# A change to a kernel

A Trainium2 kernel in Tile. Each change is traced through the code before it is run; then its result is given, and at the end why.

## The inputs

From the reference program:

~~~python
D_MODEL = 2048
BATCH = 1
SEQ = 256
DEPTH = 2
CHUNK = 64
Q_BLOCK = 128
N_A = DEPTH // 2
N_B = DEPTH - N_A
PLE_DIM = 256
RMS_EPS = 1e-6
NEG_INF = -1e30
SB_HEAD_DIM = 128
SB_HEADS = D_MODEL // SB_HEAD_DIM
SB_WIDTH = SB_HEADS * SB_HEAD_DIM
QK_NOPE_DIM = 128
QK_ROPE_DIM = 64
V_HEAD_DIM = 128
MLA_HEADS = D_MODEL // V_HEAD_DIM
Q_LORA_RANK = D_MODEL // 4
KV_LORA_RANK = D_MODEL // 4
MLA_WIDTH = MLA_HEADS * V_HEAD_DIM
QK_HEAD_DIM = QK_NOPE_DIM + QK_ROPE_DIM
ROPE_THETA = 10000.0
DEPTH_2 = 1
N_META = 16
MIX_WIDTH = D_MODEL
GLA_WIDTH = MIX_WIDTH // 2
POOL_WIDTH = MIX_WIDTH - GLA_WIDTH
GLA_HEADS = 4
GLA_DV = GLA_WIDTH // GLA_HEADS
GLA_DK = GLA_DV // 2
GLA_KW = GLA_HEADS * GLA_DK
GATE_RANK = 16
GATE_TAU = 16.0
POOL_WINDOWS = (2, 4, 8, 16)
POOL_GROUPS = len(POOL_WINDOWS)
POOL_GC = POOL_WIDTH // POOL_GROUPS
D_FF = 4 * D_MODEL
EPS = 1e-6
D_IN = 2 * GLA_KW + 2 * GLA_WIDTH + GATE_RANK + POOL_WIDTH
_drawn_inputs = setup_inputs
def setup_inputs(seed=0):
    out = dict(first_inputs(seed))
    for name, value in second_inputs(seed + 1).items():
        if name != "x":
            out[name + "_2"] = value
    return out
def setup_inputs(seed=0):
    import zlib
    import numpy as np
    out = dict(_drawn_inputs(seed))
    spreads = {}
    factors = {'norm1_w_2': 5.315,
     'gate_b_2': 6.104,
     'gla_norm_w_2': 8.0,
     'norm2_w_2': 14.298,
     'final_norm_w_2': 7.708,
     'pool_scale_2': 3.217}
    for name, (base, spread) in spreads.items():
        noise = np.random.default_rng([zlib.crc32(name.encode()), seed]).standard_normal(out[name].shape)
        drawn = base * np.exp(spread * noise) if base else spread * noise
        out[name] = __import__('jax').numpy.asarray(drawn.astype(out[name].dtype))
    for name, factor in factors.items():
        out[name] = (out[name] * factor).astype(out[name].dtype)
    return out
~~~

## The kernel

This version passes the check below. Parts that the changes do not touch are left out, as marked.

~~~python
from collections import deque
from contextlib import ExitStack
import numpy as np
import concourse.bass as bass
import concourse.tile as tile
from concourse import mybir
from concourse._compat import with_exitstack
F32 = mybir.dt.float32
F32R = mybir.dt.float32r
U32 = mybir.dt.uint32
AF = mybir.ActivationFunctionType
ALU = mybir.AluOpType
AX = mybir.AxisListType
PSUM = bass.MemoryType.PSUM
P = 128
T = 256
D = 2048
NC = D // P
H = 16
META = 16
T2 = T + META
CH = 64
EPS = 1e-6
NEG = -1e30
WB = 5
RB = 4
LAG = 3
G_PRE0, G_POST0, G_KV, G_PRE1, G_POST1, G_N1, G_N2, G_FW = (16 * i for i in range(8))
G_KVL, G_QL, G_GN, G_PS, G_GB, G_ME, G_MO, G_EPS = 128, 132, 136, 138, 146, 150, 151, 152
NG = 154
C_ID, C_TRI, C_STR, C_GLA, C_ONE, C_COS, C_SIN = 0, 128, 256, 384, 512, 640, 896
NCONST = 1152
GATES_A = {13: (), 14: (), 15: (13, 14, 15)}
BLOCKS_C = [("cl", 0)]
for _h in range(4):
    BLOCKS_C += [("ck", _h), ("cqq", _h), ("cv", 2 * _h), ("cv", 2 * _h + 1), ("cr", 2 * _h), ("cr", 2 * _h + 1)]
BLOCKS_C += [("cp", _n) for _n in range(8)]
GATES_B = (1, 3, 4, 6, 8, 10, 12, 16)
def halves(blocks):
    o = [(name, n, k) for k in range(2) for name, n in blocks[:4]]
    return o + [(name, n, k) for name, n in blocks[4:] for k in range(2)]
def plan():
    o = []
    for g in range(4):
        o += [("av", g, t) for t in range(8)]
        for h in range(4 * g, 4 * g + 4):
            o += [("aq", h, 0), ("aq", h, 1), ("ak", h, 0), ("ak", h, 1)]
            for n in GATES_A.get(h, (h,)):
                o += [("ag", n, 0), ("ag", n, 1)]
    def residual(wo, pp, pg):
        r = halves([(wo, n) for n in range(16)])
        r += [(pp, t, 0) for t in range(4)]
        r += [(pg, n, k) for k in range(2) for n in range(2)]
        r += [(pg, n, k) for n in range(2, 16) for k in range(2)]
        return r
    o += residual("oa", "pp0", "pg0")
    o += halves([("dkv", n) for n in range(5)] + [("cq", n) for n in range(4)])
    o += [("uv", g, t) for g in range(2) for t in range(2)]
    for j in range(8):
        if j in (4, 6):
            o += [("uv", j // 2, 0), ("uv", j // 2, 1)]
        o += [("uq", j, 0), ("uk", j, 0)]
        if j % 2 == 0:
            o += [("ur", j // 2, 0)]
        o += [("bg", n, k) for n in range(GATES_B[j - 1] if j else 0, GATES_B[j]) for k in range(2)]
    o += residual("ob", "pp1", "pg1")
    o += halves(BLOCKS_C)
    o += halves([("oc", n) for n in range(16)])
    for g in range(4):
        o += [("m1", 16 * g + n, k) for n in range(16) for k in range(2)]
        o += [("m2", 16 * g + n, k) for n in range(16) for k in range(2)]
    return o
class Kernel:
    def __init__(self, ctx, tc, wstream):
        self.tc, self.nc = tc, tc.nc
        self.wstream = wstream
        self.plan = plan()
        self.n_dma = self.n_split = self.n_taken = self.n_done = 0
        self.low = None
        self.raw, self.tiles, self.held = {}, {}, set()
        self.ng = 0
        self.slots = {}
        self.bg = deque()
        self.wpool = ctx.enter_context(tc.tile_pool(name="w", bufs=1))
        self.main = ctx.enter_context(tc.tile_pool(name="main", bufs=1))
        self.ps = ctx.enter_context(tc.tile_pool(name="ps", bufs=1, space=PSUM))
        self.x = self.main.tile([P, NC, T], F32, tag="x", name="x")
    def load(self):
        r = self.wpool.tile([P, 1024], F32, tag="raw", name="raw", bufs=RB)
        self.nc.sync.dma_start(out=r, in_=self.wstream[self.n_dma])
        self.raw[self.n_dma] = r
        self.n_dma += 1
    def split(self):
        nc = self.nc
        if self.low is not None:
            lo, r, hi = self.low
            nc.vector.tensor_tensor(out=lo, in0=r, in1=hi.bitcast(F32), op=ALU.subtract)
            self.low = None
        elif self.n_split < min(len(self.plan), self.n_done + WB - 1):
            i = self.n_split
            while self.n_dma < min(len(self.plan), i + RB):
                self.load()
            r = self.raw.pop(i)
            hi = self.wpool.tile([P, 1024], F32R, tag="whi", name="whi", bufs=WB)
            lo = self.wpool.tile([P, 1024], F32R, tag="wlo", name="wlo", bufs=WB)
            nc.scalar.activation(out=hi, in_=r, func=AF.Copy)
            self.tiles[i] = (hi, lo)
            self.low = (lo, r, hi)
            self.n_split += 1
    def take(self, *key):
        i = self.n_taken
        assert self.plan[i] == key, (self.plan[i], key)
        self.n_taken += 1
        while i not in self.tiles or (i == self.n_split - 1 and self.low):
            self.split()
        return self.tiles.pop(i)
    def done(self, n=1):
        self.n_done += n
    def add(self, gen):
        self.bg.append([0, gen])
    def step(self):
        for _ in range(len(self.bg)):
            task = self.bg.popleft()
            if task[0] > 0:
                task[0] -= 1
                self.bg.append(task)
                continue
            try:
                task[0] = (next(task[1]) or 1) - 1
                self.bg.append(task)
            except StopIteration:
                pass
    def tick(self):
        if self.low is None:
            self.split()
            self.step()
        else:
            self.step()
            self.split()
    def until(self, ready):
        while not ready():
            self.step()
    def drain(self):
        while self.bg:
            task = self.bg.popleft()
            if next(task[1], self) is not self:
                self.bg.append(task)
    def psum(self, tag, bufs=1):
        return self.ps.tile([P, 512], F32, tag=tag, name=tag, bufs=bufs)
    def bank(self, tag):
        while tag in self.held:
            yield 1
        self.held.add(tag)
        return self.psum(tag)
    def free(self, tag):
        self.held.discard(tag)
    def slot(self, tag, bufs):
        while self.slots.get(tag, 0) >= bufs:
            yield 1
        self.slots[tag] = self.slots.get(tag, 0) + 1
    def unslot(self, *tags):
        for tag in tags:
            self.slots[tag] -= 1
    def gps(self, n=1):
        self.until(lambda: self.ng + n <= 4)
        self.ng += n
        return self.psum("g", 4)
    def gfree(self, n=1):
        self.ng -= n
    def copy(self, out, in_, scale=1.0):
        self.nc.scalar.activation(out=out, in_=in_, func=AF.Copy, scale=scale)
    def tt(self, out, a, b, op):
        self.nc.vector.tensor_tensor(out=out, in0=a, in1=b, op=op)
    def stt(self, out, a, s, b, op0, op1):
        self.nc.vector.scalar_tensor_tensor(out=out, in0=a, scalar=s, in1=b, op0=op0, op1=op1)
    def ev_sum(self, pool, ps, out, scale=1.0):
        t = pool.tile([P, T], F32, tag="ev", name="ev", bufs=3)
        self.copy(t, ps[:, 0:T], scale)
        yield 1
        if scale == 1.0:
            self.tt(out, ps[:, T : 2 * T], t, ALU.add)
        else:
            self.stt(out, ps[:, T : 2 * T], scale, t, ALU.mult, ALU.add)
        self.gfree()
    def high(self, hi, src, gain=1.0):
        self.copy(hi, src, gain)
    def low_part(self, lo, hi, src, gain=None):
        if gain is None:
            self.tt(lo, src, hi.bitcast(F32), ALU.subtract)
        else:
            self.stt(lo, src, gain, hi.bitcast(F32), ALU.mult, ALU.subtract)
    def pair(self, xp, src, gain=None):
        self.high(xp[:, 0], src, 1.0 if gain is None else gain)
        self.low_part(xp[:, 1], xp[:, 0], src, gain)
    def mm(self, ps, lhsT, rhs, start, stop):
        self.nc.tensor.matmul(ps, lhsT, rhs, start=start, stop=stop)
    def half_ws(self, ps, w, chunks, ktot, xp, rows=slice(0, T), w0=0):
        hi, lo = w
        for kk, c in enumerate(chunks):
            s = slice(w0 + kk * P, w0 + (kk + 1) * P)
            self.mm(ps[:, 0 : 2 * T], hi[:, s], xp[:, c, :, rows], c == 0, False)
            self.mm(ps[:, T : 2 * T], lo[:, s], xp[:, c, 0, rows], False, c == ktot - 1)
    def half_ws3(self, ps, w, chunks, ktot, xp, rows, w0=0):
        hi, lo = w
        for kk, c in enumerate(chunks):
            s = slice(w0 + kk * P, w0 + (kk + 1) * P)
            self.mm(ps, hi[:, s], xp[:, c, 0, rows], c == 0, False)
            self.mm(ps, hi[:, s], xp[:, c, 1, rows], False, False)
            self.mm(ps, lo[:, s], xp[:, c, 0, rows], False, c == ktot - 1)
    def half(self, ps, name, n, h, xp, rows, evac):
        w = self.take(name, n, h)
        for q in range(2):
            chunks = range(8 * h + 4 * q, 8 * h + 4 * q + 4)
            if rows is None:
                self.half_ws(ps, w, chunks, NC, xp, w0=512 * q)
            else:
                ps = ps[:, : rows.stop - rows.start]
                self.half_ws3(ps, w, chunks, NC, xp, rows, w0=512 * q)
            if q == 1:
                self.done()
                if h == 1:
                    self.add(evac(ps))
            self.tick()
    def block(self, name, n, xp, evac, rows=None):
        ps = self.gps()
        for h in range(2):
            self.half(ps, name, n, h, xp, rows, evac)
    def blocks(self, items, mid=None):
        pss = [self.gps() for _ in items[:4]]
        for h in range(2):
            if h == 1 and mid is not None:
                mid()
            for (name, n, xp, evac, rows), ps in zip(items, pss):
                self.half(ps, name, n, h, xp, rows, evac)
        for item in items[4:]:
            self.block(*item)
    def accumulate(self, pool, acc, src, first, engine=None):
        if first:
            self.nc.scalar.activation(out=acc, in_=src, func=AF.Square)
            yield 1
        else:
            sq = pool.tile([P, T], F32, tag="sq", name="sq", bufs=2)
            self.nc.scalar.activation(out=sq, in_=src, func=AF.Square)
            yield 1
            (engine or self.nc.vector).tensor_tensor(out=acc, in0=acc, in1=sq, op=ALU.add)
    def rstd(self, pool, out, ssq, inv_n):
        n = out.shape[-1]
        nc = self.nc
        v = pool.tile([P, T2], F32, tag="rv", name="rv", bufs=1)[:, :n]
        a = pool.tile([P, T2], F32, tag="rva", name="rva", bufs=1)[:, :n]
        nc.vector.tensor_scalar(out=v, in0=ssq, scalar1=inv_n, scalar2=EPS, op0=ALU.mult, op1=ALU.add)
        nc.scalar.activation(out=a, in_=v, func=AF.Ln)
        nc.scalar.activation(out=out, in_=a, func=AF.Exp, scale=-0.5)
        yield 1
        self.stt(a, out, -0.5, out, ALU.mult, ALU.mult)
        self.tt(a, a, v, ALU.mult)
        self.stt(out, a, 1.5, out, ALU.add, ALU.mult)
    def norm(self, pool, acc, inv_n, store, wait=2):
        n = acc.shape[-1]
        yield wait
        ps = yield from self.bank("m")
        self.mm(ps[:, :n], self.ones, acc, True, True)
        yield 1
        out = pool.tile([P, n], F32, tag="nrm", name="nrm")
        yield from self.rstd(pool, out, ps[:, :n], inv_n)
        self.free("m")
        store(out)
    def log_terms(self, l, src, bias=0.0):
        nc = self.nc
        nc.scalar.activation(out=l, in_=src, func=AF.Abs, bias=bias)
        nc.scalar.activation(out=l, in_=l, func=AF.Exp, scale=-1.0)
        nc.scalar.activation(out=l, in_=l, func=AF.Ln, bias=1.0)
    def sigmoid(self, pool, z, out):
        l = pool.tile([P, T], F32, tag="sl", name="sl", bufs=2)
        self.log_terms(l, z)
        yield 1
        self.stt(out, z, 0.0, l, ALU.min, ALU.subtract)
        self.nc.scalar.activation(out=out, in_=out, func=AF.Exp)
        yield 1
    def table(self, name="natural_log_exp_and_others"):
        self.nc.scalar.preload_act_table_set(name)
    def residual(self, wo, pp, pg, ogp, pT, gpost, layer, end_prev, write):
        nc, x = self.nc, self.x
        st = ExitStack()
        S = {}
        def open_pool():
            end_prev()
            S["pool"] = pool = st.enter_context(self.tc.tile_pool(name=f"res{layer}", bufs=1, reuse_waits="tile"))
            S["out"] = pool.tile([P, NC, T], F32, tag="out", name="out")
            S["pp"] = pool.tile([P, NC, T], F32, tag="pp", name="pp")
            S["acc"] = pool.tile([P, T], F32, tag="acc", name="acc")
            praw = pool.tile([P, 2, T], F32, tag="praw", name="praw")
            nc.sync.dma_start(out=praw, in_=pT)
            pxp = pool.tile([P, 2, 2, T], F32R, tag="pxp", name="pxp")
            for c in range(2):
                self.pair(pxp[:, c], praw[:, c])
            S["pxp"] = pxp
        def evac_out(n):
            def gen(ps):
                o = S["out"][:, n]
                yield from self.ev_sum(S["pool"], ps, o)
                yield from self.accumulate(S["pool"], S["acc"], o, n == 0)
            return gen
        self.blocks([(wo, n, ogp, evac_out(n), None) for n in range(NC)], mid=open_pool)
        pool = S["pool"]
        xp = self.main.tile([P, NC, 2, T], F32R, tag="xpa", name="xpa")
        rt = {}
        def pp_tile(t):
            w = self.take(pp, t, 0)
            banks = [self.gps() for _ in range(2)]
            for b in range(2):
                for i in range(2):
                    j = 2 * b + i
                    self.half_ws3(
                        banks[b][:, i * T : (i + 1) * T], w, range(2), 2, S["pxp"], slice(0, T), j * 2 * P
                    )
                if b:
                    self.done()
                c = 4 * t + 2 * b
                self.copy(S["pp"][:, c : c + 2].rearrange("p a f -> p (a f)"), banks[b])
                self.gfree()
                self.tick()
        def chunk(i):
            if i < NC:
                rt[i] = t = pool.tile([P, T], F32, tag="rt", name="rt", bufs=4)
                self.stt(t, S["out"][:, i], gpost[:, i : i + 1], S["rs"], ALU.mult, ALU.mult)
                nc.gpsimd.tensor_tensor(out=x[:, i], in0=x[:, i], in1=t, op=ALU.add)
            c = i - 2
            if 0 <= c < NC:
                self.pair(xp[:, c], x[:, c])
        self.add(self.norm(pool, S["acc"], 1.0 / D, lambda t: S.update(rs=t), wait=1))
        for t in range(4):
            pp_tile(t)
        self.drain()
        self.table("sigmoid_and_others")
        made = 0
        while made < 6:
            chunk(made)
            made += 1
        gates = [self.gps() for _ in range(2)]
        for h in range(2):
            ws = [self.take(pg, n, h) for n in range(2)]
            for kk in range(8):
                c = 8 * h + kk
                while made < min(NC + 2, c + 6):
                    chunk(made)
                    made += 1
                s = slice(kk * P, (kk + 1) * P)
                for n in range(2):
                    hi, lo = ws[n]
                    self.mm(gates[n], hi[:, s], xp[:, c], c == 0, False)
                    self.mm(gates[n][:, T : 2 * T], lo[:, s], xp[:, c, 0], False, c == 15)
                if kk < 7:
                    self.split()
            self.done(2)
        def evac_gate(n):
            def gen(ps):
                z = pool.tile([P, T], F32, tag="gz", name="gz", bufs=3)
                s = pool.tile([P, T], F32, tag="sg", name="sg", bufs=3)
                yield from self.ev_sum(pool, ps, z)
                nc.scalar.activation(out=s, in_=z, func=AF.Sigmoid)
                yield 1
                self.tt(s, s, S["pp"][:, n], ALU.mult)
                nc.gpsimd.tensor_tensor(out=x[:, n], in0=x[:, n], in1=s, op=ALU.add)
                yield 1
                yield from write(n, pool)
            return gen
# ... lines 368 to 373 left out
def kernel_body(ctx, tc, xT, pT, metaT, gains, consts, gw2, poolw, wstream, out):
# ... lines 375 to 377 left out
    with tc.manual_schedule():
        k.table()
        g = main.tile([P, NG], F32, tag="gains", name="g")
# ... lines 381 to 384 left out
        cst = main.tile([P, NCONST], F32, tag="cst", name="cst")
# ... lines 386 to 394 left out
        pa = sA.enter_context(tc.tile_pool(name="pa", bufs=1, reuse_waits="tile"))
        xp = main.tile([P, NC, 2, T], F32R, tag="xpa", name="xpa")
        acc = pa.tile([P, T], F32, tag="acc", name="acc")
        A = {}
        def prep_a():
# ... lines 400 to 406 left out
            tok = pa.tile([P, 2], F32, tag="tok", name="tok")
            k.copy(tok, ps[:, 0:4].rearrange("p (b i) -> p b i", i=2)[:, :, 0])
            k.free("m")
            rst = pa.tile([P, 2], F32, tag="rst", name="rst")
            yield from k.rstd(pa, rst, tok, 1.0 / D)
            A["rst"] = rst
        ogp = None
        vt, qt, kt, sg = {}, {}, {}, {}
        def evac_av(grp, pss):
            def gen():
                while "rst" not in A:
                    yield 1
                v = pa.tile([P, 2, 512], F32, tag="v", name="v", bufs=2)
                for b in range(2):
                    k.copy(v[:, b], pss[b], A["rst"][:, b : b + 1])
                k.gfree(2)
                vt[grp] = v
            return gen()
        def evac_q(h, scale, dst, nm):
            def gen(ps):
                while "rs" not in A:
                    yield 1
                q = pa.tile([P, T], F32, tag=nm, name=nm, bufs=3)
                yield from k.ev_sum(pa, ps, q, scale)
                k.tt(q, q, A["rs"], ALU.mult)
                dst[h] = q
            return gen
        def evac_g(pool, h, st):
            def gen(ps):
                while "rs" not in st:
                    yield 1
                z = pool.tile([P, T], F32, tag="gz", name="gz", bufs=2)
                s = pool.tile([P, T], F32, tag="sg", name="sg", bufs=3)
                yield from k.ev_sum(pool, ps, z)
                k.tt(z, z, st["rs"], ALU.mult)
                yield from k.sigmoid(pool, z, s)
                k.tt(s, s, z, ALU.mult)
                sg[h] = s
            return gen
        def finish_head(pool, h, o, ogp, held):
            yield 1
            if h not in sg:
                src = pool.tile([P, T], F32, tag="oh", name="oh", bufs=held)
                k.copy(src, o[:, 0:T])
                k.free("o")
                yield 1
                while h not in sg:
                    yield 1
                k.tt(src, src, sg.pop(h), ALU.mult)
            else:
                src = pool.tile([P, T], F32, tag="oh", name="oh", bufs=held)
# ... lines 458 to 462 left out
        def attend_a(h):
            while h not in kt:
                yield 1
            yield LAG
# ... lines 467 to 471 left out
            l = pa.tile([P, 384], F32, tag="al", name="al", bufs=1)
            sp = pa.tile([P, 384], F32, tag="sp", name="sp", bufs=2)
            u = pa.tile([P, 384], F32, tag="u", name="u", bufs=2)
            k.log_terms(l, z[:, 0:384])
            yield 1
            k.stt(sp, z[:, 0:384], 0.0, l, ALU.max, ALU.add)
            k.stt(u, z[:, 0:384], 0.0, l, ALU.min, ALU.subtract)
            k.free("z")
            for s in (slice(0, P), slice(256, 384)):
# ... lines 481 to 485 left out
            yield 1
            k.tt(u, u, cum[:, 0:384], ALU.subtract)
            k.free("c")
            nc.scalar.activation(out=u, in_=u, func=AF.Exp)
            yield 1
            for s in (slice(0, P), slice(256, 384)):
# ... lines 492 to 499 left out
        ogp = main.tile([P, NC, 2, T], F32R, tag="xpb", name="xpb")
# ... lines 501 to 503 left out
        for grp in range(4):
            pss = [k.gps() for _ in range(2)]
            for t in range(8):
                w = k.take("av", grp, t)
                for kk in range(2):
# ... lines 509 to 517 left out
                    if made < 16:
                        k.pair(xp[:, made], x[:, made], g[:, G_PRE0 + made : G_PRE0 + made + 1])
                        made += 1
                    if grp == 0 and c == 0:
                        k.add(prep_a())
                    if c == 15:
# ... lines 524 to 531 left out
        def end_a():
            k.drain()
            sA.close()
        acc_x = main.tile([P, T2], F32, tag="accx", name="accx")
        xkv = {}
        def write0(n, pool):
            if not xkv:
                xkv[0] = main.tile([P, NC, 2, T], F32R, tag="xpb", name="xpb")
            xq, gn = xkv[0][:, n], g[:, G_KV + n : G_KV + n + 1]
            k.high(xq[:, 0], x[:, n], gn)
            yield from k.accumulate(pool, acc_x[:, :T], x[:, n], n == 0, nc.gpsimd)
            k.low_part(xq[:, 1], xq[:, 0], x[:, n], gn)
        st = k.residual("oa", "pp0", "pg0", ogp, pT[0], g[:, G_POST0 : G_POST0 + 16], 0, end_a, write0)
        sB = ExitStack()
        B = {}
        def open_b():
            k.drain()
            st.close()
            k.table()
            B["p"] = pb = sB.enter_context(tc.tile_pool(name="pb", bufs=1, reuse_waits="tile"))
            B["xp"] = main.tile([P, NC, 2, T], F32R, tag="xpa", name="xpa")
            k.add(k.norm(pb, acc_x[:, :T], 1.0 / D, lambda t: B.update(rs=t)))
            k.add(prep_b())
        def prep_b():
            for c in range(NC):
                gn = g[:, G_PRE1 + c : G_PRE1 + c + 1]
                k.high(B["xp"][:, c, 0], x[:, c], gn)
                if c % 3 == 2 or c == 15:
                    yield 1
                    for j in range(c // 3 * 3, c + 1):
                        gn = g[:, G_PRE1 + j : G_PRE1 + j + 1]
                        k.low_part(B["xp"][:, j, 1], B["xp"][:, j, 0], x[:, j], gn)
            B["ready"] = True
        def evac_lat(name, n, gain):
            def gen(ps):
                while "rs" not in B:
                    yield 1
                pb = B["p"]
                if n == 0:
                    B["raw"] = pb.tile([P, 2, 512], F32, tag="v", name="lat", bufs=2).rearrange(
                        "p a (b f) -> p (a b) f", f=T
                    )
                    B["lacc"] = pb.tile([P, T], F32, tag="k", name="lacc", bufs=4)
# ... lines 575 to 578 left out
                if n == 3:
# ... lines 580 to 583 left out
                    rs = pb.tile([P, T], F32, tag="q", name="lrs", bufs=4)
                    yield from k.rstd(pb, rs, m[:, :T], 1.0 / 512)
                    k.free("m")
                    xpl = pb.tile([P, 4, 2, T], F32R, tag=name, name=name)
# ... lines 588 to 595 left out
        def rope(dst, a):
            pb = B["p"]
            sw = pb.tile([P, T], F32, tag="sl", name="rsw", bufs=2)
            k.copy(sw[0:64], a[64:128])
            nc.vector.tensor_copy(sw[64:128], a[0:64])
            yield 1
            k.tt(sw, sw, sinT, ALU.mult)
            k.tt(a, a, cosT, ALU.mult)
            k.tt(dst, a, sw, ALU.add)
        def evac_kr(ps):
            while "rs" not in B:
                yield 1
            pb = B["p"]
            a = pb.tile([P, T], F32, tag="ra", name="ra")
            yield from k.ev_sum(pb, ps, a)
            k.tt(a, a, B["rs"], ALU.mult)
            kr = pb.tile([P, T], F32, tag="sl", name="krr", bufs=2)
            yield from rope(kr, a)
            for i, col in enumerate((G_ME, G_MO)):
                B["kr", i] = t = pb.tile([P, T], F32, tag=f"kr{i}", name=f"kr{i}")
                nc.vector.tensor_scalar(out=t, in0=kr, scalar1=g[:, col : col + 1], scalar2=None, op0=ALU.mult)
        gkv, gql = g[:, G_KVL : G_KVL + 4], g[:, G_QL : G_QL + 4]
        k.blocks([("dkv", n, xkv[0], evac_lat("ckv", n, gkv), None) for n in range(4)], mid=open_b)
        k.block("dkv", 4, xkv[0], evac_kr)
        k.until(lambda: "ready" in B)
# ... lines 621 to 623 left out
        ogp = main.tile([P, NC, 2, T], F32R, tag="xpb", name="xpb")
        qscale = 192**-0.5
        vt, qt, kt, qr = {}, {}, {}, {}
        def evac_uv(grp, pss):
            v = pb.tile([P, 2, 512], F32, tag="v", name="v", bufs=2)
            for b in range(2):
                k.copy(v[:, b], pss[b])
            k.gfree(2)
            vt[grp] = v
            return
            yield
        def evac_u(h, scale, dst, nm):
            def gen(ps):
                q = pb.tile([P, T], F32, tag=nm, name=nm, bufs=4)
                yield from k.ev_sum(pb, ps, q, scale)
                dst[h] = q
            return gen
        def evac_ur(j):
            def gen(ps):
                a = pb.tile([P, T], F32, tag="ra", name="ra")
                yield from k.ev_sum(pb, ps, a, qscale)
                q = pb.tile([P, T], F32, tag="qr", name="qr", bufs=2)
                yield from rope(q, a)
                qr[j] = q
            return gen
        def attend_b(h):
            while not (h in kt and h in qt and h // 2 in qr):
                yield 1
            yield LAG
# ... lines 653 to 658 left out
            yield 1
            nc.vector.memset(s[0:64, 64:128], NEG)
            nc.vector.memset(s[0:64, 320:384], NEG)
            nm = pb.tile([P, 2], F32, tag="nm", name="nm", bufs=2)
            sm = pb.tile([P, 2], F32, tag="sm", name="sm", bufs=2)
            w = pb.tile([P, 384], F32, tag="w", name="w", bufs=2)
            for i, c in enumerate((slice(0, 128), slice(128, 384))):
                nc.vector.tensor_reduce(out=nm[:, i : i + 1], in_=s[:, c], axis=AX.X, op=ALU.max, negate=True)
            for i, c in enumerate((slice(0, 128), slice(128, 384))):
                nc.scalar.activation(
                    out=w[:, c], in_=s[:, c], func=AF.Exp, bias=nm[:, i : i + 1], accum_out=sm[:, i : i + 1]
                )
            k.free("z")
            yield 1
            nc.vector.reciprocal(out=sm, in_=sm)
            for i, c in enumerate((slice(0, 128), slice(128, 384))):
                nc.vector.tensor_scalar(
                    out=w[:, c], in0=w[:, c], scalar1=sm[:, i : i + 1], scalar2=None, op0=ALU.mult
                )
            yield LAG
# ... lines 679 to 682 left out
            wts = pb.tile([P, 384], F32, tag="wts", name="wts", bufs=2)
# ... lines 684 to 692 left out
        def small2(name, j, xpl, evacs):
            w = k.take(name, j, 0)
            pss = [k.gps() for _ in range(2)]
            for i in range(2):
                k.half_ws(pss[i], w, range(4), 4, xpl, w0=i * 512)
                if i:
                    k.done()
                k.add(evacs[i](pss[i]))
                k.tick()
# ... lines 702 to 723 left out
        for j in range(8):
# ... lines 725 to 731 left out
            for h in hs:
                k.add(attend_b(h))
            for n in range(GATES_B[j - 1] if j else 0, GATES_B[j]):
                k.block("bg", n, B["xp"], evac_g(pb, n, B))
        def end_b():
            k.drain()
            sB.close()
        xc = {}
        def write1(n, pool):
            gn = g[:, G_N1 + n : G_N1 + n + 1]
            if not xc:
                xc[0] = main.tile([P, NC, 2, T2], F32R, tag="xpb", name="xpb")
                mt = pool.tile([P, NC, META], F32, tag="mt", name="mt")
                nc.sync.dma_start(out=mt, in_=metaT)
                xc["mt"] = mt
                msq = pool.tile([P, NC, META], F32, tag="msq", name="msq")
                nc.scalar.activation(out=msq, in_=mt, func=AF.Square)
                nc.vector.tensor_reduce(
                    out=acc_x[:, 0:META], in_=msq.rearrange("p c t -> p t c"), axis=AX.X, op=ALU.add
                )
# ... lines 752 to 759 left out
        C = {}
        def open_c():
            k.drain()
            st.close()
            C["p"] = pc = sC.enter_context(tc.tile_pool(name="pc", bufs=1, reuse_waits="tile"))
            k.table()
            k.add(k.norm(pc, acc_x, 1.0 / D, lambda t: C.update(rs=t)))
            C["glr"] = pc.tile([P, T2], F32, tag="glr", name="glr")
            C["gw2"] = pc.tile([P, 512], F32, tag="gw2", name="gw2")
            nc.sync.dma_start(out=C["gw2"], in_=gw2)
            C["reset"] = pc.tile([P, T2], F32, tag="reset", name="reset")
            nc.vector.memset(C["reset"], 1.0)
            nc.vector.memset(C["reset"][:, META:].rearrange("p (n c) -> p n c", c=CH)[:, :, 0:1], 0.0)
            C["mix"] = main.tile([P, NC, 2, T], F32R, tag="xpa", name="xpa")
            C["sm"] = pc.tile([P, 2, P], F32, tag="sm", name="sm")
            nc.vector.memset(C["sm"], 0.0)
        full, toks = slice(0, T2), slice(META, T2)
        def evac_lr(ps):
            while "rs" not in C:
                yield 1
            k.tt(C["glr"], ps, C["rs"], ALU.mult)
            k.gfree()
        def evac_ck(h):
            def gen(ps):
                while "rs" not in C:
                    yield 1
                yield from k.slot("k", 2)
                C["k", h] = C["p"].tile([P, T2], F32, tag="k", name="k", bufs=2)
                k.tt(C["k", h], ps, C["rs"], ALU.mult)
                k.gfree()
            return gen
        def evac_cq(h):
            def gen(ps):
                while "rs" not in C:
                    yield 1
                yield from k.slot("q", 2)
                C["q", h] = C["p"].tile([P, T], F32, tag="q", name="q", bufs=2)
                k.stt(C["q", h], ps, P**-0.5, C["rs"][:, META:], ALU.mult, ALU.mult)
                k.gfree()
            return gen
        def evac_v(h, j):
            def gen(ps):
                while "rs" not in C:
                    yield 1
                pc = C["p"]
                t = pc.tile([P, T2], F32, tag="vt", name="vt", bufs=2)
# ... lines 806 to 813 left out
                if j == 0:
                    yield from k.slot("v", 2)
                    C["v_", h] = pc.tile([P, 2, 256], F32, tag="v", name="v", bufs=2)
                    C["vm_", h] = pc.tile([META, 256], F32, tag="vm", name="vm", bufs=2)
# ... lines 818 to 824 left out
        def evac_r(n):
            def gen(ps):
                pc = C["p"]
                yield from k.slot("r", 4)
                z = pc.tile([P, T], F32, tag="gz", name="gz", bufs=2)
                s = pc.tile([P, T], F32, tag="r", name="r", bufs=4)
                k.tt(z, ps, C["rs"][:, META:], ALU.mult)
                k.gfree()
                yield from k.sigmoid(pc, z, s)
                k.tt(s, s, z, ALU.mult)
                C["r", n] = s
            return gen
        def gla_head(h):
            pc = C["p"]
            tl = lambda nm, n=T2: pc.tile([P, n], F32, tag=nm, name=nm, bufs=1)
            if ("v", h) not in C:
                while ("v", h) not in C:
                    yield 1
                yield LAG
# ... lines 844 to 850 left out
            yield 1
            nc.vector.tensor_scalar(out=zm, in0=zg, scalar1=b, scalar2=0.0, op0=ALU.add, op1=ALU.min)
            k.free("z")
            k.tt(zm, zm, l, ALU.subtract)
            G = tl("G")
            nc.vector.tensor_tensor_scan(
                out=G, data0=C["reset"], data1=zm, initial=0.0, op0=ALU.mult, op1=ALU.add
            )
            kd, eg, en = tl("gl"), tl("eg"), tl("en", T)
            Gx = G[:, META:].rearrange("p (n c) -> p n c", c=CH)
            k.tt(kd[:, 0:META], G[:, META - 1 : META].to_broadcast([P, META]), G[:, 0:META], ALU.subtract)
            k.tt(
                kd[:, META:].rearrange("p (n c) -> p n c", c=CH),
                Gx[:, :, CH - 1 : CH].to_broadcast([P, 4, CH]),
                Gx,
                ALU.subtract,
            )
            nc.scalar.activation(out=eg, in_=G, func=AF.Exp, scale=1 / 16)
            nc.scalar.activation(out=en, in_=G[:, META:], func=AF.Exp, scale=-1 / 16)
            nc.scalar.activation(out=kd, in_=kd, func=AF.Exp, scale=1 / 16)
            yield 1
            qd, ki = tl("qd", T), tl("ki", T)
# ... lines 873 to 886 left out
            ke, kem = tl("en", T), pc.tile([META, P], F32, tag="kem", name="kem")
# ... lines 888 to 891 left out
            for b in range(2):
                nc.vector.copy_predicated(sm[:, b], glam.bitcast(U32), sc[:, b * P : (b + 1) * P])
            k.free("z")
            yield LAG
            S = [tl(f"S{n}", 256) for n in range(4)]
            d = {}
            for tag, ns in (("m", (1, 3)), ("c", (0,)), ("z", (2,))):
                ds = yield from k.bank(tag)
                for i, n in enumerate(ns):
                    d[n] = ds[:, i * 256 : (i + 1) * 256]
                    if n == 0:
                        k.mm(d[n], kem, vm, True, True)
                    else:
                        b, r = divmod(n - 1, 2)
                        r = slice(r * CH, (r + 1) * CH)
                        k.mm(d[n], ke[r, b * P : (b + 1) * P], vh[r, b], True, True)
            yield 1
            nc.vector.tensor_copy(S[0], d[0])
            for n in range(1, 4):
                e = META + CH * n - 1
# ... lines 912 to 932 left out
        def gla_out(h, o):
            pc = C["p"]
            tl = lambda nm, n=T2: pc.tile([P, n], F32, tag=nm, name=nm, bufs=1)
            yield 1
            O = tl("O", 512)
            sq = tl("osq", 512)
            k.copy(O, o)
            nc.scalar.activation(out=sq, in_=o, func=AF.Square)
            k.free("o")
            yield 1
# ... lines 943 to 949 left out
            k.free("m")
            while ("r", 2 * h + 1) not in C:
                yield 1
            for j in range(2):
# ... lines 954 to 964 left out
        def gla():
            for h in range(4):
                yield from gla_head(h)
                yield 1
        def evac_pu(n):
            def gen(ps):
                pc = C["p"]
                if n % 2 == 0:
                    C["pu"] = pc.tile([P, 2, T2], F32, tag="pu", name="pu", bufs=2)
                    C["pw"] = pc.tile([P, 2, 256], F32, tag="pw", name="pw", bufs=2)
                    nc.sync.dma_start(out=C["pw"], in_=poolw[:, ORDER[n // 2]])
                k.tt(C["pu"][:, n % 2], ps, C["rs"], ALU.mult)
                k.gfree()
                if n % 2:
                    yield 1
                    yield from pool_group(n // 2, C["pu"], C["pw"])
            return gen
        ORDER = (3, 2, 1, 0)
        def pool_group(i, pu, pw):
# ... lines 984 to 988 left out
            while nw < w:
                lo = first + nw
                if 2 * nw == w:
                    lo = META
                t = pc.tile([P, 2, T2], F32, tag=tags[0], name=tags[0], bufs=1)
                k.tt(t[:, :, lo:], cur[:, :, lo:], cur[:, :, lo - nw : T2 - nw], ALU.add)
                cur, first, nw = t, lo, 2 * nw
                tags.reverse()
            y = pc.tile([P, 2, T], F32, tag="py", name="py", bufs=1)
            k.stt(y, cur[:, :, META:], 1.0 / w, pu[:, :, META:], ALU.mult, ALU.subtract)
            yield LAG
            ps = yield from k.bank("m")
# ... lines 1001 to 1019 left out
        def item(name, n):
            evac, rows = {
                "cl": lambda: (evac_lr, full),
                "ck": lambda: (evac_ck(n), full),
                "cqq": lambda: (evac_cq(n), toks),
                "cv": lambda: (evac_v(n // 2, n % 2), full),
                "cr": lambda: (evac_r(n), toks),
                "cp": lambda: (evac_pu(n), full),
            }[name]()
            return (name, n, xc[0], evac, rows)
        def start_c():
            open_c()
            k.add(gla())
        k.blocks([item(*b) for b in BLOCKS_C], mid=start_c)
        sD = ExitStack()
        E = {}
        def open_d():
            k.drain()
            sC.close()
            E["p"] = pd = sD.enter_context(tc.tile_pool(name="pd", bufs=1, reuse_waits="tile"))
            E["acc"] = pd.tile([P, T], F32, tag="acc", name="acc")
            E["z"] = main.tile([P, NC, 2, T], F32R, tag="xpb", name="xpb")
            E["h"] = pd.tile([P, NC, T], F32, tag="h", name="h")
        def evac_oc(n):
            def gen(ps):
                pd = E["p"]
                t = pd.tile([P, T], F32, tag="t", name="t", bufs=2)
                yield from k.ev_sum(pd, ps, t)
                k.tt(x[:, n], x[:, n], t, ALU.add)
                z, gn = E["z"][:, n], g[:, G_N2 + n : G_N2 + n + 1]
                k.high(z[:, 0], x[:, n], gn)
                yield from k.accumulate(pd, E["acc"], x[:, n], n == 0)
                k.low_part(z[:, 1], z[:, 0], x[:, n], gn)
            return gen
        k.until(lambda: C.get("heads") == 4)
        k.blocks([("oc", n, C["mix"], evac_oc(n), None) for n in range(NC)], mid=open_d)
        def norm_d():
            pd = E["p"]
            yield 2
            ps = yield from k.bank("m")
            ssq = ps[:, :T]
            k.mm(ssq, k.ones, E["acc"], True, True)
            yield 1
            E["rs2"] = rs2 = pd.tile([P, T], F32, tag="rs2", name="rs2")
            nc.vector.tensor_scalar(out=rs2, in0=ssq, scalar1=1.0 / D, scalar2=EPS, op0=ALU.mult, op1=ALU.add)
            nc.vector.reciprocal(out=rs2, in_=rs2)
            k.free("m")
        def evac_m1(n):
            def gen(ps):
                pd = E["p"]
                u = pd.tile([P, T], F32, tag="u", name="u", bufs=2)
                yield from k.ev_sum(pd, ps, u)
                k.stt(u, u, 0.0, u, ALU.max, ALU.mult)
                z = E["hid"][:, n]
                k.high(z[:, 0], u)
                yield 1
                k.low_part(z[:, 1], z[:, 0], u)
            return gen
        def evac_m2(grp, n):
            def gen(ps):
                pd = E["p"]
                h = E["h"][:, n]
                if grp == 0:
                    yield from k.ev_sum(pd, ps, h)
                else:
                    k.tt(h, ps[:, 0:T], h, ALU.add)
                    k.tt(h, ps[:, T : 2 * T], h, ALU.add)
# ... lines 1087 to 1095 left out
        for grp in range(4):
            E["hid"] = hid = main.tile([P, NC, 2, T], F32R, tag="xpa", name="xpa")
            for n in range(NC):
                k.block("m1", 16 * grp + n, E["z"], evac_m1(n))
                if grp == 0 and n == 1:
                    k.add(norm_d())
            k.drain()
# ... lines 1103 to 1109 left out
        for i in range(4):
            o = pd.tile([P, 4, T], F32, tag="fo", name="fo", bufs=4)
            for j in range(4):
                eng = nc.gpsimd if j == 0 else nc.vector
                eng.tensor_tensor(out=o[:, j], in0=E["h"][:, 4 * i + j], in1=fin["rs"], op=ALU.mult)
            nc.sync.dma_start(out=out[:, 4 * i : 4 * i + 4], in_=o)
        sD.close()
def _ws(w, kt):
    K, N = w.shape
    a = w.reshape(K // (kt * P), kt, P, N // P, P)
    return a.transpose(3, 0, 2, 1, 4).reshape(N // P, K // (kt * P), P, kt * P)
def _mv(w):
    K, N = w.shape
    a = w.reshape(K // 256, 2, P, N // 512, 512)
    return a.transpose(3, 0, 2, 1, 4).reshape(N // 512, K // 256, P, 1024)
def _small(w):
    K, N = w.shape
    nb = 1024 // K
    a = w.reshape(K // P, P, N // (nb * P), nb, P)
    return a.transpose(2, 1, 3, 0, 4).reshape(N // (nb * P), 1, P, 1024)
def _weights(i):
# ... lines 1131 to 1166 left out
    t["m2"] = np.concatenate([_ws(m2[j], 8) for j in range(4)], 0)
    order = plan()
    return np.stack([t[name][a, b] for name, a, b in order])
def _cols(v):
    return np.asarray(v).reshape(-1, P).T
def _gains(i):
    e = np.zeros((P, 1), np.float32)
    me, mo = e.copy(), e.copy()
    me[0:32], me[64:96] = 1, 1
    mo[32:64], mo[96:128] = 1, 1
    parts = [
        _cols(i["norm_pre"][0]), _cols(i["norm_post"][0]), _cols(i["kv_norm"]), _cols(i["norm_pre"][1]),
        _cols(i["norm_post"][1]), _cols(i["norm1_w_2"][0]), _cols(i["norm2_w_2"][0]), _cols(i["final_norm_w_2"]),
        _cols(i["kv_latent_norm"]), _cols(i["q_latent_norm"][0]), _cols(i["gla_norm_w_2"][0]),
        _cols(i["pool_scale_2"][0]), _cols(i["gate_b_2"][0]), me, mo, e, e,
    ]
    return np.ascontiguousarray(np.concatenate(parts, 1), dtype=np.float32)
def _consts():
    f = np.float32
    i = np.arange(P)
    ident = np.eye(P, dtype=f)
    tri = (i[:, None] > i[None, :]).astype(f)
    strict = (i[None, :] > i[:, None]).astype(f)
    gla = ((i[:, None] <= i[None, :]) & (i[:, None] // CH == i[None, :] // CH)).astype(f)
    ones = np.ones((P, P), f)
    inv = f(1.0) / np.power(f(10000.0), np.arange(0, 64, 2, dtype=f) / f(64), dtype=f)
    ang = np.arange(T, dtype=f)[:, None] * inv[None, :]
    cos, sin = np.cos(ang).T, np.sin(ang).T
    c = np.concatenate([cos] * 4, 0)
    s = np.concatenate([-sin, -sin, sin, sin], 0)
    return np.ascontiguousarray(np.concatenate([ident, tri, strict, gla, ones, c, s], 1), dtype=f)
def kernel(**inputs):
# ... lines 1199 to 1218 left out
    args = [
        nc.dram_tensor(n, a.shape, _mybir.dt.from_np(a.dtype), kind="ExternalInput").ap()
        for n, a in arrays.items()
    ]
    out = nc.dram_tensor("out", (P, NC, T), F32, kind="ExternalOutput").ap()
# ... lines 1224 to 1229 left out
~~~

## The check

Each version is built for the chip and then run in the instruction-level simulator with its race detector on. The run must end, and the outputs must be finite and agree with the reference within bounds. A version can fail by a data race, a semaphore race, a deadlock, NaN or inf, wrong values, a read of memory that it has not written, or a refusal by the build. The simulator fills memory that was never written with NaN and refuses most reads of bytes that still belong to an earlier tile. Tile gives a tile its slot at its first write; tiles of one tag take their slots in the order in which the code first writes them, while other ready work may be reordered; a deadlock over slots is found when the kernel is built.

## Change 1, to the kernel above

~~~diff
--- before.py
+++ after.py
@@ -76,7 +76,7 @@
         self.wstream = wstream
         self.plan = plan()
         self.n_dma = self.n_split = self.n_taken = self.n_done = 0
-        self.low = None
+        self.low = deque()
         self.raw, self.tiles, self.held = {}, {}, set()
         self.ng = 0
         self.slots = {}
@@ -90,29 +90,33 @@
         self.nc.sync.dma_start(out=r, in_=self.wstream[self.n_dma])
         self.raw[self.n_dma] = r
         self.n_dma += 1
-    def split(self):
-        nc = self.nc
-        if self.low is not None:
-            lo, r, hi = self.low
-            nc.vector.tensor_tensor(out=lo, in0=r, in1=hi.bitcast(F32), op=ALU.subtract)
-            self.low = None
-        elif self.n_split < min(len(self.plan), self.n_done + WB - 1):
+    def split_high(self):
+        if self.n_split < min(len(self.plan), self.n_done + WB - 1):
             i = self.n_split
-            while self.n_dma < min(len(self.plan), i + RB):
+            while self.n_dma < min(len(self.plan), (self.low[0][0] if self.low else i) + RB):
                 self.load()
             r = self.raw.pop(i)
             hi = self.wpool.tile([P, 1024], F32R, tag="whi", name="whi", bufs=WB)
             lo = self.wpool.tile([P, 1024], F32R, tag="wlo", name="wlo", bufs=WB)
-            nc.scalar.activation(out=hi, in_=r, func=AF.Copy)
+            self.nc.scalar.activation(out=hi, in_=r, func=AF.Copy)
             self.tiles[i] = (hi, lo)
-            self.low = (lo, r, hi)
+            self.low.append((i, lo, r, hi))
             self.n_split += 1
+    def split_low(self, n):
+        while len(self.low) > n:
+            _, lo, r, hi = self.low.popleft()
+            self.nc.vector.tensor_tensor(out=lo, in0=r, in1=hi.bitcast(F32), op=ALU.subtract)
+    def split(self):
+        self.split_high()
+        self.split_low(0)
     def take(self, *key):
         i = self.n_taken
         assert self.plan[i] == key, (self.plan[i], key)
         self.n_taken += 1
-        while i not in self.tiles or (i == self.n_split - 1 and self.low):
-            self.split()
+        if i not in self.tiles:
+            self.split_high()
+        if self.low and self.low[-1][0] <= i:
+            self.split_low(0)
         return self.tiles.pop(i)
     def done(self, n=1):
         self.n_done += n
@@ -131,12 +135,10 @@
             except StopIteration:
                 pass
     def tick(self):
-        if self.low is None:
-            self.split()
-            self.step()
-        else:
-            self.step()
-            self.split()
+        n = self.n_split
+        self.split_high()
+        self.step()
+        self.split_low(self.n_split - n)
     def until(self, ready):
         while not ready():
             self.step()
~~~

### Trace

1. The diff, hunk by hunk.
   - `__init__`: `self.low` changes from `None` or one tuple to a `deque()`.
   - `split` becomes `split_high` (raw loads, ScalarE copy into `whi`, tiles of tags `raw` (4 slots), `whi` and `wlo` (5 slots each)) and `split_low(n)` (VectorE subtract into `wlo`). `split` now does both.
   - The load bound becomes `(self.low[0][0] if self.low else i) + RB`.
   - `take`: the `while` becomes one `split_high` plus a conditional flush.
   - `tick`: high, step, then `split_low(self.n_split - n)`.
   - No PSUM bank, shape or explicit semaphore is touched.

2. How long can the queue get? `split_high` appends at most one entry. In `tick`, if a high part was made, `self.n_split - n` is 1 and the queue is cut to one entry; if none was made it is 0 and the queue is emptied. `split` ends with `split_low(0)`. In `take`, a new high part has index i, so `self.low[-1][0] <= i` holds and the queue is emptied. Between calls the queue therefore holds zero or one entry, and two only inside `tick` or `take`. The printed generators run by `step` call neither `take` nor `tick`, so `n` is not disturbed; `values_b` and parts of the generators are not shown.

3. Is `raw.pop(i)` always served? First trip: queue empty, i = 0, bound 0 + 4, so loads 0 to 3 are emitted by then and `raw.pop(0)` finds its tile. Next `tick` with queue [0]: i = 1, bound 0 + 4, nothing more is loaded, and `raw.pop(1)` finds tile 1. Then `split_low(1)` pops 0 and leaves [1]. Next: i = 2, bound 1 + 4, load 4 is emitted. In general the queue head is m = i - 1 or absent, so `n_dma` is at least i + 3, or the plan length near the end. Tile i is present at every trip.

4. Can load j take a `raw` slot whose old tile still has an unemitted reader? Tile j reuses the slot of j - 4, whose readers are the copy into `hi` and `in0=r` of the subtract. With head m the largest load is m + 3, which displaces m - 1; `popleft` works in index order, so m - 1 has already been subtracted. With the queue empty the largest load is i + 3, which displaces i - 1, also subtracted. Concretely, load 4 above is emitted only after the subtract of tile 0. Had the bound stayed at `i + RB`, load 4 would have come at i = 1 with tile 0's subtract still pending; the new bound is exactly what prevents that. Every slot wait is on instructions emitted earlier, so no cycle arises here.

5. The `whi` and `wlo` slots. The guard `self.n_split < min(len(self.plan), self.n_done + WB - 1)` gives i ≤ n_done + 3. Tile i displaces i - 5 ≤ n_done - 2, whose matmuls were emitted before its `done`. A middle trip: n_done = 10 permits i up to 13, displacing 8, which is done. `wlo` differs from before: the `tile()` call for i + 1 can now come before the first write of i. Slots are given at first write, and the writes follow `popleft` order, i then i + 1, the same order as the calls. The delayed write of `wlo` i comes later than its guard, when `n_done` can only be larger, so its predecessor is finished too.

6. Could a matmul read `lo` before its subtract is emitted? The suspicious case is queue [i, i+1] at `take` of i: `self.low[-1][0] <= i` would be false and `lo` of i would stay unwritten. Step 2 rules that out on entry. Besides an empty queue with i not in `tiles`, which becomes [i] and is flushed, the remaining cases are these.
   - [] with i in `tiles`: its low part was written.
   - [i]: flushed.
   - [i+1] or higher: i left the queue earlier by `popleft`.
   - i not in `tiles`, queue [i-1] on entry: it becomes [i-1, i], the test holds with i ≤ i, and both are written.

   All cases end with `lo` of i written in program order before `half_ws` reads `lo[:, s]`, and Tile places the semaphore from the tracked dependency.

7. Is a single `split_high` in place of the loop enough? `take` of i - 1 left `n_split` at i or more, so if i is missing then `n_split == i`, and one call makes it, provided i < n_done + 4. The replaced `while` could leave only by meeting the same guard, and `done` calls are unchanged, so the guard is met whenever the new code needs it. In the gate block, `ws = [self.take(pg, n, h) for n in range(2)]` takes two tiles before `done(2)`: the second index is n_done + 1, inside the guard.

8. The gate loop's `if kk < 7: self.split()`. Each call now makes a whole tile. With two tiles taken and not done, indices up to n_done + 3 may be made: two further tiles. Later calls find the guard false and `split_low(0)` has nothing to pop. Nothing overruns, and the two extra tiles go to slots counted in step 5.

9. The end of the plan. For the last index N - 1, loads stop at `len(self.plan)` and `split_high` stops at `n_split = N`. A leftover entry is emptied by the next `tick`, where `n_split - n` is 0, or by `take` of N - 1. No subtract is left unemitted.

10. Operands and neighbours. The copy is still `out=hi, in_=r` on ScalarE and the subtract still reads two SBUF tiles starting at partition 0, so the VectorE hazard of inputs in different quadrants does not occur. Between the copy and its subtract, `step` puts background work on both engines. The subtract needs only `r` and `hi`, and no generator shown reads them. A consecutive producer and consumer on different engines is ordered by Tile's semaphores. Truth tests on the deque (`if self.low`) replace the `None` tests, and no printed line still uses the old form.

11. Background pacing. Each `tick` still runs `step` once, as before, so bank and slot holders advance at the same points against the matmuls. Only the weight loads, copies and subtracts move. They share no pool tag with the generators, and space does not change. The av loop's inner lines are partly left out; whichever of `split` or `tick` they call falls under step 2.

12. Weighing. No fault was met. The riskiest new access is the later read of `r` by the delayed subtract while loads run ahead. It is closed by `(self.low[0][0] if self.low else i) + RB`, with the flush in `take` closing the `lo` read. The forecast is that this version passes.

Verdict before the run: it passes the check (chance of passing: 95 in 100).

### Result

The version passed the check.

## Why change 1 passed

A near version deadlocked:

~~~text
DeadlockException: Deadlock detected!
Tile raw_9817 (needed by I-9818, InstDMACopy from kernel.py::90) is waiting for a slot of tag 'raw' (without tag= or offset=, a tile's tag is its name) of pool 'w' (bufs=4); all of that tag's slots are held by raw_9712, raw_9760, raw_9781, raw_9799.
If the tiles on a line above must be live at the same time, raise bufs= for their tag or give some of them another tag.
  line 1226, in kernel: with _tile.TileContext(nc) as tc:
~~~

From that version to this one:

~~~diff
--- before.py
+++ after.py
@@ -94,5 +94,5 @@
         if self.n_split < min(len(self.plan), self.n_done + WB - 1):
             i = self.n_split
-            while self.n_dma < min(len(self.plan), i + RB):
+            while self.n_dma < min(len(self.plan), (self.low[0][0] if self.low else i) + RB):
                 self.load()
             r = self.raw.pop(i)
~~~

The weak place is the raw ring. A high part may now be made while the previous tile's subtract is still queued, and that subtract reads `in0=r`. `raw` has 4 slots (`RB = 4`). With tile m at the head of the queue, `(self.low[0][0] if self.low else i) + RB` lets loads reach m + 3, which displaces m - 1. `popleft` works in index order, so the subtract of m - 1 has already been emitted and its slot can be released.

The near version's bound was `i + RB`. With m = i - 1 queued, it emits the load of i + 3 = m + 4, which needs the slot of tile m. That tile's subtract is emitted only later, by `split_low`.

The message matches: a DMA from `load` waits for tag `raw` of pool `w` with all 4 slots held. It shows the slot shortage; it does not name the holder's missing reader, which is read from the code. Tile's rules as stated with the check say that a deadlock over slots is found when the kernel is built.

The trace in hindsight. The forecast was right. Step 4 decided it: it named the load bound, and the near version's message confirms a shortage on that tag. The recount agrees: head m, loads to m + 3, displaced tile m - 1.

Step 3's "`n_dma` is at least i + 3, or the plan length near the end" holds: it is i + 3 with tile i - 1 queued and i + 4 with the queue empty.

The example in steps 3 and 4, queue [0] and load 4 at i = 1, is not borne out. A `take` or `split` that makes tile 0 leaves the queue empty, by step 2. In the example, loads 0 to 3 are emitted close together, while the numbers of the four holders in the message lie 18 to 48 apart, so the shortage came at a later load. The rule with head m is unaffected. Step 2's "two only inside `tick` or `take`" leaves out `split`, which also makes its high part before it empties the queue; nothing rests on that.

Steps 2 and 11 rested on partly left-out lines (`values_b`, the av loop). The pass settles those doubts for the simulator; the chip was not run.

To carry over. When a change delays a reader of a ring tile past the point where further loads are emitted, recount the load-ahead bound from the oldest tile with an unemitted reader, not from the newest index.
